# A change to a kernel

A Trainium2 kernel in raw Bass. Each change is traced through the code before it is run; then its result is given, and at the end why.

## The inputs

From the reference program:

~~~python
D_MODEL = 1024
BATCH = 1
SEQ = 256
DEPTH = 2
GRID_W = 64
CTX_LEN = 256
EPS = 1e-6
M_HEADS = 4
M_DH = D_MODEL // M_HEADS
M_WIDTH = M_HEADS * M_DH
M_CHUNK = 128
A_HEADS = 8
A_DH = D_MODEL // (2 * A_HEADS)
A_WIDTH = A_HEADS * 2 * A_DH
Q_BLOCK = 128
ROPE_BASE = 10000.0
H_WIDTH = D_MODEL
H_EMB = 33
H_FFN = 64
H_DECAY_MIN_PCT = 0.3
H_DECAY_MAX_PCT = 1.5
SHORT_CONV = 3
N_EXPERTS = 32
N_GROUPS = 4
TOPK_GROUPS = 1
TOP_K = 2
D_EXPERT = 512
MOE_BLOCK = 128
IN_SPLITS = (M_WIDTH, M_WIDTH, M_WIDTH, M_WIDTH, 4 * M_HEADS,
             A_WIDTH, A_WIDTH, A_WIDTH,
             H_WIDTH, H_WIDTH, H_WIDTH,
             3 * D_MODEL)
D_IN = sum(IN_SPLITS)
kernel_name = 'hybrid_mlstm_diffattn_hyena_moe_dit'
~~~

The reference program's inputs, by name, type and shape:

~~~text
x: float32 [1, 256, 1024]
c: float32 [1, 1024]
ctx: float32 [1, 256, 1024]
c_ctx: float32 [1024]
mod_w: float32 [2, 1024, 6144]
mod_b: float32 [2, 6144]
norm1_g: float32 [2, 1024]
norm2_g: float32 [2, 1024]
w_in: float32 [2, 1024, 13328]
merge_b: float32 [2, 3072]
m_conv_w: float32 [2, 3, 2048]
m_conv_b: float32 [2, 2048]
m_gate_b: float32 [2, 16]
m_norm_g: float32 [2, 256]
a_qnorm_g: float32 [2, 64]
a_knorm_g: float32 [2, 64]
a_lambda: float32 [2, 4, 64]
a_subln_g: float32 [2, 128]
h_conv_w: float32 [2, 3, 3072]
h_conv_b: float32 [2, 3072]
h_ffn_w1: float32 [2, 33, 64]
h_ffn_b1: float32 [2, 64]
h_ffn_w2: float32 [2, 64, 64]
h_ffn_b2: float32 [2, 64]
h_ffn_w3: float32 [2, 64, 2048]
h_freq: float32 [2, 64]
h_decay: float32 [2, 2048]
h_bias: float32 [2, 1024]
w_br_m: float32 [2, 1024, 1024]
w_br_a: float32 [2, 1024, 1024]
w_br_h: float32 [2, 1024, 1024]
w_out: float32 [2, 1024, 1024]
router_w: float32 [1024, 32]
router_b: float32 [32]
e_w1: float32 [2, 32, 1024, 512]
e_w3: float32 [2, 32, 1024, 512]
e_w2: float32 [2, 32, 512, 1024]
~~~

## The kernel

This version passes the check below. Parts that the changes do not touch are left out, as marked.

~~~python
import math
from contextlib import ExitStack, contextmanager
import numpy as np
import concourse.bass as bass
from concourse import mybir
P = 128
D = 1024
KC = D // P
SEQ = 256
NTOK = 2 * SEQ
DEPTH = 2
EPS = 1e-6
M_HEADS, M_DH = 4, 256
A_HEADS, A_DH = 8, 64
N_EXP, N_GRP, D_EXP, TOP_K = 32, 4, 512, 2
# ... lines 16 to 33 left out
C_QG, C_KG, C_SUB, C_MN = 208, 209, 210, 211
# ... lines 35 to 48 left out
class Early:
# ... lines 50 to 52 left out
    def issue(self, sp, i, dst, src):
        sp.dma_start(dst, src).then_inc(self.sems[i], 16)
# ... lines 55 to 63 left out
class Transfers:
# ... lines 65 to 67 left out
    def issue(self, sp, i, dst, src):
        sp.dma_start(dst, src).then_inc(self.sems[i], 16)
# ... lines 70 to 72 left out
class Chain:
    def __init__(self, eng, sem, base=0):
        self.eng, self.sem, self.base, self.n = eng, sem, base, 0
    def then(self, ins):
# ... lines 77 to 109 left out
def split_accumulate(pe, out, lhs, rhs, n, before=None):
# ... lines 111 to 144 left out
    t0, ns = spans(l)
# ... lines 146 to 181 left out
    for dst, src in filter_consts(K, 0)[2:4]:
        K.first.issue(act, 9, dst, src)
def load_first(sp, K):
    for dst, src in filter_consts(K, 0)[:2]:
        K.first.issue(sp, 12, dst, src)
    K.first.issue(sp, 5, K.X[:, :, :], K.A["xT"])
    for dst, src in filter_consts(K, 0)[4:6]:
# ... lines 189 to 191 left out
    for dst, src in ((K.modb, K.A["d_modb"]), (K.ident, K.A["d_ident"])):
# ... lines 193 to 199 left out
    for dst, src in constants:
# ... lines 201 to 208 left out
def stage_norm_filter(nc, K, l):
# ... lines 210 to 213 left out
    with stage(nc, *names) as (consts_in, late_consts_in, ones_set, tanh_done, silu_done, modulated, rows_copied, mod_turned, mod_step, layer_done, sin_in, sin_done,
# ... lines 215 to 232 left out
        pieces = [(tt, n) for n in (2, 3, 0, 1) for tt in range(2)]
# ... lines 234 to 240 left out
        K.mix_ahead = following = Ahead(nc, f"hyena{l}")
# ... lines 242 to 261 left out
        def _(act):
            def square():
                for k in range(KC):
                    act.activation(K.H[:, k, :], K.X[:, k, :], ACT.Square).then_inc(x_squared, 1)
# ... lines 266 to 282 left out
            act.wait_ge(chain, delta_step)
# ... lines 284 to 298 left out
            act.activation(rstd, total, ACT.Ln, scale=1.0 / D, bias=K.eps).then_inc(rooted, 1)
            act.wait_ge(rooted, 1)
            act.activation(rstd, rstd, ACT.Exp, scale=-0.5).then_inc(rooted, 1)
# ... lines 302 to 343 left out
        def _(pe):
# ... lines 345 to 399 left out
            pe.wait_ge(rooted, 1)
# ... lines 401 to 419 left out
        def _(v):
            ch = Chain(v, chain)
            def magnitudes():
                v.scalar_tensor_tensor(out=delta, in0=delta, scalar=-1.0, in1=delta, op0=ALU.mult, op1=ALU.max).then_inc(chain, 1)
# ... lines 424 to 477 left out
            v.wait_ge(rooted, 2)
# ... lines 479 to 525 left out
def stage_hyena(nc, K, l):
    t0, ns = spans(l)
# ... lines 528 to 530 left out
    with stage(nc, *names) as (tile_in0, tile_in1, tile_used, projected, centred, convolved, z_ready, z_turned,
# ... lines 532 to 537 left out
        K.merge_ahead = ahead = Ahead(nc, f"merge{l}2")
# ... lines 539 to 708 left out
        def _(v):
# ... lines 710 to 719 left out
            def convolve(ch, u, s, j):
                src, dst = seqs(projection(j, s)), seqs((x0[s], x1, vv)[j])
# ... lines 722 to 726 left out
                v.scalar_tensor_tensor(out=dst[:, :, 0:SEQ - 1], in0=src[:, :, 1:],
                                       scalar=K.cols[:, l, bass.ds(u + (C_HCW + 48 + 8 * j), 1)],
                                       in1=dst[:, :, 0:SEQ - 1], op0=ALU.mult, op1=ALU.add).then_inc(convolved, 1)
# ... lines 730 to 801 left out
    t0, ns = spans(l)
# ... lines 803 to 811 left out
        K.mix_ahead = following = Ahead(nc, f"mix{l}{branch}")
# ... lines 813 to 1025 left out
def stage_out(nc, K, l):
    t0, ns = spans(l)
    nt = ns * SEQ
    with stage(nc, "tile_in0", "tile_in1", "projected", "added", "squared", "summed", "w_rounded", "w_split", "y_rounded",
# ... lines 1030 to 1050 left out
        def _(pe):
            pe.sem_inc(added, 4 * ns)
            for u in range(KC // 2):
# ... lines 1054 to 1056 left out
                for c in range(2):
                    pe.wait_ge(added, (u * 2 + c + 1) * ns)
# ... lines 1059 to 1062 left out
            for k in range(KC):
                pe.wait_ge(squared, k + 1)
                last = pe.matmul(K.ps[:, 4, t0:], K.ones, K.H[:, k, t0:], start=(k == 0), stop=(k == KC - 1))
            last.then_inc(summed, 1)
        @block.scalar
        def _(act):
# ... lines 1069 to 1082 left out
            for u in range(KC // 2):
                for c in range(2):
                    act.wait_ge(added, (u * 2 + c + 5) * ns)
                    act.activation(K.H[:, u * 2 + c, t0:], K.X[:, u * 2 + c, t0:], ACT.Square).then_inc(squared, 1)
                if u + 2 < KC // 2:
                    weights(u + 2)
            act.wait_ge(squared, KC)
        @block.vector
        def _(v):
# ... lines 1092 to 1103 left out
            def tile(u, s):
                for c in range(2):
                    v.wait_ge(projected, u * 2 + c + 1)
                    for q in range(2 - ns, 2):
                        x = K.X[:, bass.ds(u * 2 + c, 1), q * SEQ:q * SEQ + SEQ].rearrange("p a t -> p (a t)")
                        v.scalar_tensor_tensor(out=x, in0=K.ps[:, 2 * s + c, q * SEQ - t0:q * SEQ - t0 + SEQ],
                                               scalar=K.mod[:, bass.ds(u * 2 + (48 * l + G1 + c), 1), q:q + 1].rearrange("p a b -> p (a b)"),
                                               in1=x, op0=ALU.mult, op1=ALU.add).then_inc(added, 1)
# ... lines 1112 to 1115 left out
            v.wait_ge(added, ns * (KC + 4))
def stage_attention(nc, K, l):
    t0, ns = spans(l)
# ... lines 1119 to 1122 left out
    names = ("consts_in", "tile_in0", "tile_in1", "lam_step", "lam_sum", "q_projected", "k_projected", "v_projected",
             "squared", "v_copied", "summed", "rooted", "normed", "rotated", "roped", "scored", "maxed", "exped",
             "weighted", "turned", "copied", "mixed", "o_squared", "o_summed", "o_rooted", "unit_out", "chain", "acts",
             "root_logs", "o_logs", "w_rounded", "w_split", "vt_copied", "v_turned")
    with stage(nc, *names) as (consts_in, tile_in0, tile_in1, lam_step, lam_sum, q_projected, k_projected, v_projected,
                               squared, v_copied, summed, rooted, normed, rotated, roped, scored, maxed, exped,
                               weighted, turned, copied, mixed, o_squared, o_summed, o_rooted, unit_out, chain,
                               acts, root_logs, o_logs, w_rounded, w_split, vt_copied, v_turned), nc.Block() as block:
        tile_in = [tile_in0, tile_in1]
        raw = [K.ring(s).rearrange("p (j k c) -> p j k c", j=3, k=KC) for s in range(2)]
        K.merge_ahead = ahead = Ahead(nc, f"merge{l}1")
# ... lines 1134 to 1149 left out
        lam = K.f(146, 8)
        prod = K.f(147, 2)[0:A_DH, :]
# ... lines 1152 to 1157 stand in the diff
            sp.dma_start(rope, K.A["d_rope"]).then_inc(consts_in, 16)
            def load(u, s):
# ... lines 1160 to 1167 left out
        def _(pe):
# ... lines 1169 to 1189 left out
            def project(u, j, ks, done, ahead_of=None):
                if 0 in ks:
                    pe.wait_ge(w_split, u * 3 + (j + 2))
                last = products(j, starts[j], ks, ahead_of)
# ... lines 1194 to 1202 stand in the diff
                pe.wait_ge(normed, u * 2 + 2)
                pe.wait_ge(o_rooted, u)
# ... lines 1205 to 1233 left out
            def step(u, s, first=False, more=True):
# ... lines 1235 to 1239 left out
                    o_sums(u - 1)
                v(0, 1, 2, 3)
# ... lines 1242 to 1248 stand in the diff
                        gate_products(pe, K, l, 1, ahead, 0, range(4 * n, 4 * n + 4))
                    if n == nq - 1:
                        for piece in pieces[nq:]:
# ... lines 1252 to 1275 left out
        def _(act):
# ... lines 1277 to 1294 left out
            def square(u, j):
                act.wait_ge((q_projected, k_projected)[j], u + 1)
                act.activation(sq[j][:, starts[j]:], K.ps[:, j, starts[j]:], ACT.Square).then_inc(squared, 1)
# ... lines 1298 to 1313 left out
            def o_root(u):
                act.wait_ge(o_summed, u + 1)
                act.wait_ge(unit_out, u)
                act.activation(ors[:, t0:], K.ps[:, 3, t0:], ACT.Ln, scale=1.0 / P, bias=K.eps).then_inc(o_logs, 1)
# ... lines 1318 to 1328 stand in the diff
                if more:
                    copy_v(u + 1)
# ... lines 1331 to 1335 left out
                for n in range(1, nq):
                    exps(u, n)
                    copy(u, n - 1)
                    if n == 1 and more:
                        values(u + 1, 1 - s)
# ... lines 1341 to 1350 stand in the diff
                    weights(u + 2, s, 1, q_projected)
                    weights(u + 2, s, 2, k_projected)
            for j in range(3):
# ... lines 1354 to 1361 stand in the diff
            step(0, 0, first=True)
            with act.Fori(0, KC // 2 - 2) as i:
# ... lines 1364 to 1366 left out
            step(KC - 2, 0, then=False)
# ... lines 1368 to 1370 left out
        def _(v):
# ... lines 1372 to 1391 left out
            def weights(u, s, j):
                v.wait_ge(w_rounded, u * 3 + (j + 1))
# ... lines 1394 to 1401 stand in the diff
                v.wait_ge(rotated, u + 1)
                for j in range(2):
                    lat = qk[j][s][:, SEQ:]
                    ch.then(v.tensor_tensor(tmp[j], K.ps[:, 3, j * SEQ:j * SEQ + SEQ], rope[:, 1, :], ALU.mult))
                    ch.then(v.tensor_tensor(lat, lat, rope[:, 0, :], ALU.mult))
# ... lines 1407 to 1412 left out
                for n, (q0, keys) in enumerate(qtiles):
                    v.wait_ge(scored, u * nq + n + 1)
                    ch.then(v.tensor_reduce(st[:, n, 2, :], K.ps[:, 4:6, 0:keys], AX.X, ALU.max))
# ... lines 1416 to 1420 left out
                    ch.then(v.reciprocal(st[:, n, 3, :], st[:, n, 1, :]))
                    ch.wait()
                    ch.then(v.tensor_tensor(st[:, n, 3, 1:2], st[:, n, 3, 1:2], lam[:, 3:4], ALU.mult))
# ... lines 1424 to 1427 left out
                    ch.then(v.tensor_scalar(w[n % 2][:, 0:keys], pr[n % 2][:, 0, 0:keys], st[:, n, 3, 0:1], None, ALU.mult))
# ... lines 1429 to 1431 left out
                    if n == 1 and then:
                        weights(u + 2, s, 0)
                if then:
# ... lines 1435 to 1442 left out
            unit(KC - 2, 0, then=False)
            unit(KC - 1, 1, then=False, last=True)
# ... lines 1445 to 1448 left out
def stage_mlstm(nc, K, l):
    t0, ns = spans(l)
# ... lines 1451 to 1457 left out
    with stage(nc, *names) as (raw_in0, raw_in1, w_rounded, w_split, qk_projected, centred, tapped, tanhed, qk_ready, v_projected,
# ... lines 1459 to 1475 left out
        K.merge_ahead = ahead = Ahead(nc, f"merge{l}0")
# ... lines 1477 to 1485 left out
        LAST = M_HEADS - 1
# ... lines 1487 to 1514 left out
        def _(pe):
# ... lines 1516 to 1574 left out
            def mix(h):
                for n, (t, d) in enumerate(outs):
# ... lines 1577 to 1580 left out
                    src = sources(t, d)
                    bank = K.ps[:, 4 + n % 4, 0:257]
                    accumulate(pe, bank, lambda i: W[d][:, src[i], t * P:t * P + P], lambda i: V[:, src[i], :],
                               len(src)).then_inc(summed, 1)
            def turn(h):
                pe.wait_ge(scaled, h * NT + NT)
                pe.wait_ge(tapped, min(h + 2, LAST) * 4 + 2)
# ... lines 1588 to 1609 left out
            pe.wait_ge(o_tanhed, 2 * LAST + 1)
            gate_products(pe, K, l, 0, ahead, 0, range(KC))
            turn(M_HEADS - 1)
            pe.wait_ge(unit_out, 2 * LAST)
            gate_products(pe, K, l, 0, ahead, 1, range(KC))
        @block.scalar
        def _(act):
# ... lines 1617 to 1686 left out
            def root(h):
                act.preload_act_table_set(LN_EXP)
                for i, t in enumerate(tiles):
                    act.wait_ge(normed, h * NO + 2 * i + 2)
                    act.wait_ge(squared, h * NT + i)
                    act.activation(junk, K.hs[:, t, h, :], ACT.Square, accum_out=sums[:, h, i:i + 1]).then_inc(squared, 1)
                act.wait_ge(squared, h * NT + NT)
                act.activation(sums[:, h, :], sums[:, h, :], ACT.Ln, scale=1.0 / M_DH, bias=K.eps).then_inc(root_step, 1)
                act.wait_ge(root_step, h + 1)
                act.activation(sums[:, h, :], sums[:, h, :], ACT.Exp, scale=-0.5).then_inc(rooted, 1)
# ... lines 1697 to 1707 left out
            for h in range(LAST):
                prepare(h + 1)
                act.wait_ge(summed, h * NO + NO)
# ... lines 1711 to 1724 left out
        def _(v):
# ... lines 1726 to 1763 left out
            def prepare(h, which):
                for j in which:
# ... lines 1766 to 1769 left out
                    src = K.ps[:, j, first[j]:].rearrange("p (s t) -> p s t", s=n)
                    dst = qk[j][:, j % 2, first[j]:].rearrange("p (s t) -> p s t", s=n)
# ... lines 1772 to 1776 left out
                    v.scalar_tensor_tensor(out=dst[:, :, 0:SEQ - 1], in0=src[:, :, 1:], scalar=tap(2),
                                           in1=dst[:, :, 0:SEQ - 1], op0=ALU.mult, op1=ALU.add).then_inc(tapped, 1)
# ... lines 1779 to 1783 left out
            def scale(h):
                v.wait_ge(rooted, h + 1)
# ... lines 1786 to 1834 left out
            def outputs(h):
                for n in range(0, NO, 4):
# ... lines 1837 to 1840 left out
                    v.wait_ge(summed, h * NO + n + 4)
# ... lines 1842 to 1865 left out
            for h in range(LAST):
# ... lines 1867 to 1872 left out
            gate(LAST)
            emit(M_HEADS - 2)
            split_ahead(v, K, 0, ahead, 0)
            outputs(LAST)
            scale(LAST)
            emit(LAST)
# ... lines 1879 to 1888 left out
def expert_tiles(K, l, e, s):
    up = lambda kib: K.f(kib, KC * D_EXP).rearrange("p (k f) -> p k f", k=KC)
    down = lambda kib: K.f(kib, 4 * D).rearrange("p (f d) -> p f d", f=4)
    places = (up(104 + 48 * s), up(120 + 48 * s), down(136 + 48 * s))
    return [(dst, K.A[w][l, bass.ds(e, 1)].rearrange("a p (k f) -> p (a k) f", k=k))
            for dst, w, k in zip(places, ("e_w1", "e_w3", "e_w2"), (KC, KC, 4))]
def stage_moe(nc, K, l):
    t0, ns = spans(l)
# ... lines 1897 to 1905 left out
    names = ("rooted", "scaled", "normed", "v_normed", "h_split", "slots_ready", "rows_made", "rows_copied", "diags", "w_ready", "pt_ready", "y_rounded", "y_split", "consts_in", "logits", "logits_copied", "logits_turned", "exped", "routed", "counted", "h_turned",
             "h_copied", "onehot", "gathered", "sorted_", "starts_turned", "starts_ready",
             "o_in1", "o_in3", "o_in2", "o_taken", "o_half", "o_up", "o_tanh", "o_step", "o_gated", "o_turned", "o_copied", "o_down", "o_out", "o_back", "o_stored",
             "up_in0", "up_in1", "up_in2", "up_in3", "w2_in0", "w2_in1",
             "taken", "half_up", "up", "tanh_done", "gate_step", "gated", "g_turned", "g_copied", "down_done", "y_out", "y_back", "stored",
             "y_turned", "combined", "added", "combine_step", "chain", "o_placed", "o_rounded", "o_split", "o_combined", "result_out")
    with stage(nc, *names) as (rooted, scaled, normed, v_normed, h_split, slots_ready, rows_made, rows_copied, diags, w_ready, pt_ready, y_rounded, y_split, consts_in, logits, logits_copied, logits_turned, exped, routed, counted, h_turned,
                               h_copied, onehot, gathered, sorted_, starts_turned, starts_ready,
                               o_in1, o_in3, o_in2, o_taken, o_half, o_up, o_tanh, o_step, o_gated, o_turned, o_copied, o_down, o_out, o_back, o_stored,
                               up_in0, up_in1, up_in2, up_in3, w2_in0, w2_in1,
                               taken, half_up, up, tanh_done, gate_step, gated, g_turned, g_copied, down_done, y_out, y_back, stored,
                               y_turned, combined, added, combine_step, chain, o_placed, o_rounded, o_split, o_combined, result_out):
        direct = ns == 1
        slot_at, over_at, place_of = (K.f(88 + 0.25 * i, n) for i, n in enumerate((N_EXP, 16, 1)))
        up_in = [[up_in0, up_in1], [up_in2, up_in3]]
        w2_in = [w2_in0, w2_in1]
        w1, w3, w2 = ([expert_tiles(K, l, 0, s)[i][0] for s in range(2)] for i in range(3))
# ... lines 1923 to 1944 left out
        def block_of(blocks, q):
            return next(m for m, b in enumerate(blocks + group) if b[0] + (len(blocks) - sum(x[2] for x in blocks) if m >= len(blocks) else 0) == q)
        def last_of(blocks, q):
            return max(m for m, b in enumerate(blocks) if b[0] == q)
        def load_up(sp, e, s, i):
            sp.dma_start(*expert_tiles(K, l, e, s)[i]).then_inc(up_in[s][i], 16)
        def load_down(sp, e, s):
            sp.dma_start(*expert_tiles(K, l, e, s)[2]).then_inc(w2_in[s], 16)
# ... lines 1953 to 1978 left out
        with nc.Block() as block:
# ... lines 1980 to 2094 left out
            def _(act):
                act.activation(rstd, total, ACT.Ln, scale=1.0 / D, bias=K.eps).then_inc(rooted, 1)
                act.wait_ge(rooted, 1)
                act.activation(rstd, rstd, ACT.Exp, scale=-0.5).then_inc(rooted, 1)
# ... lines 2099 to 2127 left out
            def _(v):
# ... lines 2129 to 2132 left out
                v.wait_ge(rooted, 2)
# ... lines 2134 to 2281 left out
                else:
                    do(v.tensor_copy(ints[:, START:START + 32], start[0:1, :]))
                    for i, j in enumerate((1, 4)):
# ... lines 2285 to 2291 left out
                do(v.tensor_scalar(steps, steps, cumb[:, N_EXP - 1:N_EXP], float(OVER_STEP), ALU.is_lt, ALU.mult))
# ... lines 2293 to 2295 left out
                for j, o in enumerate((first, second)):
# ... lines 2297 to 2311 left out
        if direct:
# ... lines 2313 to 2319 left out
            d_dest, w_hi, w_lo = ([tiled(K.r(kib + j, nt)) for j in range(2)] for kib in (76, 78, 80))
            w_raw = [tiled(K.f(82 + j, nt)) for j in range(2)]
            raised = lambda i: K.ps[:, i, 0:HF]
# ... lines 2323 to 2329 stand in the diff
                def _(sp):
                    def refill(k, s, freed=None):
                        for i, sem in enumerate((half_up, up, down_done)):
                            sp.wait_ge(sem, k + 1)
                            if freed is not None:
# ... lines 2335 to 2340 stand in the diff
                        refill(k, k)
                    with sp.Fori(0, (FIRST - 2 - OPEN) // 2) as i:
                        for s in range(2):
                            refill(i * 2 + (s + OPEN), s)
                    n = number(sp)
                    for sem in (half_up, up, down_done):
                        sp.wait_ge(sem, FIRST - 1)
                    for sem in (o_half, o_up, o_down):
                        sp.sem_inc(sem, 1)
                    with sp.Fori(0, over_steps) as i:
                        with sp.If(n > i * OVER_STEP):
                            for b in (i * OVER_STEP + j for j in range(OVER_STEP)):
                                e = sp.value_load(ints[0:1, bass.ds(b + OVER_E, 1)], min_val=0, max_val=N_EXP - 1)
                                for (dst, src), used, landed in zip(expert_tiles(K, l, e, 0), (o_half, o_up, o_down), (o_in1, o_in3, o_in2)):
                                    sp.wait_ge(used, b + 1)
# ... lines 2356 to 2363 stand in the diff
                    sp.wait_ge(result_out, KC // 2 * 16)
                @block.tensor
                def _(pe):
# ... lines 2367 to 2372 left out
                        return last
                    def turn(s):
# ... lines 2375 to 2382 stand in the diff
                        return last
                    def combine(s, begin=False, end=False):
                        for m in range(4):
                            for n, y in enumerate((y_hi[s], y_lo[s])):
# ... lines 2387 to 2391 left out
                    def row(r):
# ... lines 2393 to 2396 left out
                        for n, part in enumerate(parts):
                            last = pe.matmul(row_bank(r), K.ones_r, part.rearrange("p t n -> p (t n)"), start=(n == 0), stop=(n == len(parts) - 1))
                        last.then_inc(rows_made, 1)
                    def expert(k, s, first=False):
                        pe.wait_ge(taken, k + 1)
                        for i in range(2):
                            pe.wait_ge(up_in[s][i], (k - s) * 8 + 16)
                            raise_one(s, i).then_inc((half_up, up)[i], 1)
                            if first:
                                for r in (2 * i, 2 * i + 1):
                                    row(r)
                        if first:
                            pe.wait_ge(rows_copied, 4)
                        else:
                            pe.wait_ge(y_split, k)
                            combine(1 - s, begin=isinstance(k, int) and k == 1).then_inc(combined, 1)
                        pe.wait_ge(gated, k + 1)
                        turn(s).then_inc(g_turned, 1)
                        pe.wait_ge(g_copied, k + 1)
                        pe.wait_ge(w2_in[s], (k - s) * 8 + 16)
                        lower_one(s).then_inc(down_done, 1)
                    def finish(k, s, end=False):
                        pe.wait_ge(y_split, k + 1)
                        combine(s, end=end).then_inc(combined, 1)
                    for k in range(OPEN):
                        expert(k, k, first=k == 0)
                    with pe.Fori(0, (FIRST - OPEN) // 2) as i:
                        for s in range(2):
                            expert(i * 2 + (s + OPEN), s)
                    finish(FIRST - 1, 1)
                    n = number(pe)
                    with pe.Fori(0, over_steps) as i:
                        with pe.If(n > i * OVER_STEP):
                            for b in (i * OVER_STEP + j for j in range(OVER_STEP)):
# ... lines 2431 to 2437 left out
                                pe.wait_ge(o_copied, b + 1)
                                pe.wait_ge(o_in2, b * 16 + 16)
# ... lines 2440 to 2446 stand in the diff
                            pe.wait_ge(up_in[s][i], (k - s) * 8 + 16)
                            raise_one(s, i).then_inc((half_up, up)[i], 1)
                        if m:
                            finish(k - 1, 1 - s)
# ... lines 2451 to 2458 stand in the diff
                    act.preload_act_table(ACT.Exp)
                    def expert(k, s, first=False):
                        act.wait_ge(half_up, k + 1)
                        act.activation(th[s], raised(0), ACT.Tanh, scale=0.5).then_inc(tanh_done, 1)
                        if first:
                            for r in range(4):
                                act.wait_ge(rows_made, r + 1)
                                act.activation(rows[:, r, :], row_bank(r), ACT.Copy).then_inc(rows_copied, 1)
                        act.wait_ge(g_turned, k + 1)
                        act.activation(gT[s], raised(0).rearrange("p (j h t) -> p j h t", j=2, h=2), ACT.Copy).then_inc(g_copied, 1)
                        act.wait_ge(down_done, k + 1)
                        act.wait_ge(pt_ready, k + 1)
                        if first or (isinstance(k, int) and k == 1):
                            pass
                        else:
                            act.wait_ge(combined, k - 1)
                        act.activation(y_hi[s], lowered, ACT.Copy, scale=w_slot[s]).then_inc(y_rounded, 1)
                    for k in range(OPEN):
                        expert(k, k, first=k == 0)
                    with act.Fori(0, (FIRST - OPEN) // 2) as i:
                        for s in range(2):
                            expert(i * 2 + (s + OPEN), s)
                    n = number(act)
                    act.wait_ge(combined, FIRST)
                    with act.Fori(0, over_steps) as i:
                        with act.If(n > i * OVER_STEP):
                            for b in (i * OVER_STEP + j for j in range(OVER_STEP)):
# ... lines 2486 to 2490 left out
                                act.wait_ge(o_down, b + 2)
                                act.wait_ge(o_placed, b + 1)
# ... lines 2493 to 2499 stand in the diff
                    def take(k, s):
                        r = v.value_load(ints[0:1, bass.ds(k + START, 1)], min_val=0, max_val=A)
# ... lines 2502 to 2521 left out
                    def place(k, s):
                        slot = slot_at[:, bass.ds(k, 1)]
                        if not (isinstance(k, int) and k < 2):
                            v.wait_ge(combined, k - 1)
# ... lines 2526 to 2528 left out
                        if not (isinstance(k, int) and k == 0):
# ... lines 2530 to 2537 left out
                    def expert(k, s, then=True, alone=False):
                        if not alone:
                            split(k - 1, 1 - s)
                        v.wait_ge(tanh_done, k + 1)
                        v.scalar_tensor_tensor(out=part, in0=th[s], scalar=1.0, in1=raised(0), op0=ALU.add,
                                               op1=ALU.mult).then_inc(gate_step, 1)
                        place(k, s)
                        v.wait_ge(up, k + 1)
                        v.wait_ge(gate_step, k + 1)
                        v.scalar_tensor_tensor(out=g, in0=part, scalar=0.5, in1=raised(1), op0=ALU.mult,
                                               op1=ALU.mult).then_inc(gated, 1)
                        if then:
                            take(k + 2, s)
                        v.wait_ge(g_turned, k + 1)
# ... lines 2552 to 2554 left out
                    for k in range(OPEN):
                        expert(k, k, alone=k == 0)
                    with v.Fori(0, (FIRST - 2 - OPEN) // 2) as i:
                        for s in range(2):
                            expert(i * 2 + (s + OPEN), s)
                    for k in range(FIRST - 2, FIRST):
                        expert(k, k % 2, then=False)
                    split(FIRST - 1, 1)
                    v.wait_ge(combined, FIRST)
                    n = number(v)
                    v.sem_inc(o_step, 1)
                    v.sem_inc(o_combined, 1)
                    with v.Fori(0, over_steps) as i:
                        with v.If(n > i * OVER_STEP):
                            for b in (i * OVER_STEP + j for j in range(OVER_STEP)):
# ... lines 2570 to 2573 left out
                                v.wait_ge(o_combined, b + 1)
                                weigh(0, slot).then_inc(o_placed, 1)
# ... lines 2576 to 2582 left out
                                v.wait_ge(o_placed, b + 1)
                                v.wait_ge(o_rounded, b + 1)
                                mark(0, slot).then_inc(o_stored, 1)
                                v.wait_ge(o_stored, b + 1)
                                v.scalar_tensor_tensor(out=y_lo[0], in0=lowered, scalar=w_slot[0], in1=y_hi[0].bitcast(F32),
                                                       op0=ALU.mult, op1=ALU.subtract).then_inc(o_split, 1)
# ... lines 2589 to 2596 stand in the diff
                        v.scalar_tensor_tensor(out=K.X[:, d, SEQ:], in0=total_of(d), scalar=K.mod[:, 48 * l + G2 + d, 1:2],
                                               in1=K.X[:, d, SEQ:], op0=ALU.mult, op1=ALU.add).then_inc(added, 1)
                    v.wait_ge(added, KC)
# ... lines 2600 to 2606 left out
        with nc.Block() as block:
            number = lambda eng: eng.value_load(ints[0:1, OVER_N:OVER_N + 1], min_val=0, max_val=n_over)
            @block.sync
            def _(sp):
                def refill(p, s, k, block, freed=None):
                    e = sp.value_load(ints[0:1, bass.ds(block + EXPERT, 1)], min_val=0, max_val=N_EXP - 1) if EXTRAS else p + 2
                    for i, sem in enumerate((half_up, up, down_done)):
                        sp.wait_ge(sem, k + 1)
                        if freed is not None:
                            sp.wait_ge((o_half, o_up, o_down)[i], freed)
                        if i < 2:
                            load_up(sp, e, s, i)
                        else:
                            load_down(sp, e, s)
                if ns == 2:
                    load_down(sp, 1, 1)
                def refills(blocks, p, k, qs):
                    for q in qs:
                        refill(q + p, q % 2, last_of(blocks, q) + k, block_of(blocks, q + 2) + k)
# ... lines 2626 to 2630 left out
                for sem in (half_up, up, down_done):
# ... lines 2632 to 2634 left out
                with sp.Fori(0, over_steps) as i:
                    with sp.If(n > i * OVER_STEP):
                        for b in (i * OVER_STEP + j for j in range(OVER_STEP)):
                            e = sp.value_load(ints[0:1, bass.ds(b + OVER_E, 1)], min_val=0, max_val=N_EXP - 1)
                            for (dst, src), used, landed in zip(expert_tiles(K, l, e, 0), (o_half, o_up, o_down), (o_in1, o_in3, o_in2)):
                                sp.wait_ge(used, b + 1)
                                sp.dma_start(dst, src).then_inc(landed, 16)
                refill(N_EXP - 6, 0, FIRST_BLOCKS - 2, FIRST_BLOCKS, n + 1)
                refill(N_EXP - 5, 1, FIRST_BLOCKS - 1, FIRST_BLOCKS + 1)
                for m in range(2):
                    refill(N_EXP - 4 + m, m, FIRST_BLOCKS + m, FIRST_BLOCKS + m + 2)
            @block.tensor
            def _(pe):
# ... lines 2648 to 2663 left out
                def expert(k, s, p=None, first=False, rows=False, after_extra=False):
                    pe.wait_ge(taken, k + (1 if p is not None else 2))
                    for i in range(2):
                        if p is not None:
                            pe.wait_ge(up_in[s][i], (p - s) * 8 + 16)
                        raise_half(pe, s, i, range(KC)).then_inc((half_up, up)[i], 1)
                        if rows:
                            pe.wait_ge(y_out, k)
                            for r in (2 * i, 2 * i + 1):
                                row(r)
                    if rows:
                        pe.wait_ge(rows_copied, 4)
                    if not first:
                        back(k - 1, s if p is None else 1 - s, after_extra)
                    pe.wait_ge(gated, k + 1)
                    turn_gated(pe, s).then_inc(g_turned, 1)
                    pe.wait_ge(g_copied, k + 1)
                    if p is not None:
                        pe.wait_ge(w2_in[s], (p - s) * 8 + 16)
                    lower(pe, s).then_inc(down_done, 1)
# ... lines 2684 to 2717 left out
            def _(act):
                act.preload_act_table(ACT.Exp)
                def expert(e, s, with_rows=False):
                    act.wait_ge(half_up, e + 1)
                    act.activation(th[s], K.ps[:, 4 * s, 0:HF], ACT.Tanh, scale=0.5).then_inc(tanh_done, 1)
                    if with_rows:
                        for r in range(4):
                            act.wait_ge(rows_made, r + 1)
                            act.activation(rows[:, r, :], K.ps[:, (2, 6, 2, 6)[r], 0:nt], ACT.Copy).then_inc(rows_copied, 1)
                    act.wait_ge(g_turned, e + 1)
                    act.activation(gT[s], gated_turned(s), ACT.Copy).then_inc(g_copied, 1)
                    act.wait_ge(down_done, e + 1)
                    act.activation(y[s], K.ps[:, 4 * s + 2, :], ACT.Copy).then_inc(y_out, 1)
# ... lines 2731 to 2752 left out
            def _(v):
# ... lines 2754 to 2784 left out
                def expert(e, s, then=None, before=None, beside=()):
                    v.wait_ge(tanh_done, e + 1)
                    v.scalar_tensor_tensor(out=part, in0=th[s], scalar=1.0, in1=K.ps[:, 4 * s, 0:HF], op0=ALU.add,
                                           op1=ALU.mult).then_inc(gate_step, 1)
                    if beside:
                        weigh(beside)
                    v.wait_ge(up, e + 1)
                    v.wait_ge(gate_step, e + 1)
                    v.scalar_tensor_tensor(out=g, in0=part, scalar=0.5, in1=K.ps[:, 4 * s + 1, 0:HF], op0=ALU.mult,
                                           op1=ALU.mult).then_inc(gated, 1)
                    if before is not None:
                        store(e - 1, before)
                    if then is not None:
                        take(then, s)
                    v.wait_ge(g_turned, e + 1)
# ... lines 2800 to 2850 left out
        with nc.Block() as block:
# ... lines 2852 to 2860 left out
            def _(v):
                def place(c):
                    v.tensor_scalar(pt[:, c, :], rows[:, 0, :], slot_of[:, c:c + 1], None, ALU.is_equal).then_inc(combine_step, 1)
                    v.wait_ge(combine_step, c + 1)
# ... lines 2865 to 2873 left out
                for d in range(KC):
                    v.wait_ge(combined, d + 1)
                    for q in range(2 - ns, 2):
                        v.scalar_tensor_tensor(out=K.X[:, d, q * SEQ:q * SEQ + SEQ], in0=K.ps[:, 2 + d % banks, q * SEQ - t0:q * SEQ - t0 + SEQ],
                                               scalar=K.mod[:, 48 * l + G2 + d, q:q + 1], in1=K.X[:, d, q * SEQ:q * SEQ + SEQ],
                                               op0=ALU.mult, op1=ALU.add).then_inc(added, 1)
                v.wait_ge(added, KC * ns)
            @block.tensor
            def _(pe):
                def turn(c):
                    for hf in range(2):
# ... lines 2885 to 2889 left out
                        last.then_inc(y_turned, 1)
                def products(c, d):
# ... lines 2892 to 2894 left out
                    if c == SC - 1:
                        last.then_inc(combined, 1)
# ... lines 2897 to 2904 left out
                for d in range(banks, KC):
                    pe.wait_ge(added, (d - banks + 1) * ns)
# ... lines 2907 to 2909 left out
            def _(act):
                for n in range(2 * SC):
                    act.wait_ge(y_turned, n + 1)
# ... lines 2913 to 2916 left out
    K = Core(A)
# ... lines 2918 to 2931 left out
        K.f, K.r = place, rounded_at
        K.i = lambda kib, n: place(kib, n).bitcast(I32)
        K.ring = lambda s, n=3072: place(64 + 12 * s, n)
        chunked = lambda kib: K.f(kib, KC * NTOK).rearrange("p (k t) -> p k t", k=KC)
        K.X, K.H, K.Y, K.YB = chunked(0), chunked(16), chunked(32), chunked(48)
        K.dft = K.f(172, 4 * 2 * SEQ).rearrange("p (c t n) -> p c t n", c=4, t=2)
        K.spec = K.f(180, 2 * 2 * D).rearrange("p (c f n) -> p c f n", c=2, f=2)
        K.neg_m = K.f(132, 8 * NTOK).rearrange("p (r t) -> p r t", r=8)
        K.gate_cols = K.f(148, 2 * 4 * 36).rearrange("p (j t r) -> p j t r", j=2, t=4)
        K.masks = K.f(150, 2 * 2 * SEQ).rearrange("p (d b t) -> p d b t", d=2, b=2)
        K.hs = K.f(154, 4 * D).rearrange("p (t h c) -> p t h c", t=4, h=M_HEADS)
        K.og = K.YB
        K.Hhi, K.Hlo = (K.r(kib, KC * NTOK).rearrange("p (k t) -> p k t", k=KC) for kib in (16, 88))
# ... lines 2945 to 2949 left out
        before = sb("before", [P, P]); K.before = before[:, :]
# ... lines 2951 to 2963 left out
        K.ps = ps[:, :, :]
        K.early = Early(nc, 4)
        K.first = Transfers(nc, "first_in", 13)
# ... lines 2967 to 3045 left out
        for row, src in ((0, 0), (32, 8), (64, 4), (96, 12)):
# ... lines 3047 to 3089 left out
~~~

## The check

Each version is built for the chip and then run in the instruction-level simulator with its race detector on. The run must end, and the outputs must be finite and agree with the reference within bounds. A version can fail by a data race, a semaphore race, a deadlock, NaN or inf, wrong values, a read of memory that it has not written, or a refusal by the build. The simulator fills memory that was never written with NaN and refuses most reads of bytes that still belong to an earlier tile.

## Change 1, to the kernel above

~~~diff
--- before.py
+++ after.py
@@ -1152,6 +1152,7 @@
         gsub = K.f(148, 1)
         widths = (nt, NTOK)
         starts = (t0, 0)
+        sides = (0, 1) if ns == 2 else (1, 0)
         CHAIN = 4 * nq + 4
         @block.sync
         def _(sp):
@@ -1194,9 +1195,9 @@
                 if KC - 1 in ks:
                     last.then_inc(done, 1)
             def sums(u):
-                for j in range(2):
-                    pe.wait_ge(squared, u * 2 + (j + 1))
-                    if j == 0:
+                for n, j in enumerate(sides):
+                    pe.wait_ge(squared, u * 2 + (n + 1))
+                    if n == 0:
                         pe.wait_ge(exped, u * nq)
                     pe.matmul(K.ps[:, 4 + j, starts[j]:], K.group64, sq[j][:, starts[j]:], start=True, stop=True).then_inc(summed, 1)
             def rotate(u, s):
@@ -1242,7 +1243,9 @@
                 rotate(u, s)
                 v(4, 5, 6, 7)
                 score(u, s, 0)
-                pieces = [lambda: q(0, 1, 2, 3), lambda: q(4, 5, 6, 7), lambda: k(0, 1, 2, 3), lambda: k(4, 5, 6, 7)]
+                first_side, second_side = (q, k) if ns == 2 else (k, q)
+                pieces = [lambda: first_side(0, 1, 2, 3), lambda: first_side(4, 5, 6, 7),
+                          lambda: second_side(0, 1, 2, 3), lambda: second_side(4, 5, 6, 7)]
                 for n in range(nq):
                     pieces[n]()
                     if not more and n < 2:
@@ -1318,11 +1321,11 @@
                 act.wait_ge(o_logs, u + 1)
                 act.activation(ors[:, t0:], ors[:, t0:], ACT.Exp, scale=-0.5).then_inc(o_rooted, 1)
             def step(u, s, first=False, more=True, then=True):
-                for j in range(2):
-                    act.wait_ge(summed, u * 2 + j + 1)
+                for n, j in enumerate(sides):
+                    act.wait_ge(summed, u * 2 + n + 1)
                     t = slice(starts[j], NTOK)
                     act.activation(rs[j][:, t], K.ps[:, 4 + j, t], ACT.Ln, scale=1.0 / A_DH, bias=K.eps).then_inc(root_logs, 1)
-                    act.wait_ge(root_logs, u * 2 + (j + 1))
+                    act.wait_ge(root_logs, u * 2 + (n + 1))
                     act.activation(rs[j][:, t], rs[j][:, t], ACT.Exp, scale=-0.5).then_inc(rooted, 1)
                 if not first:
                     o_root(u - 1)
@@ -1341,10 +1344,10 @@
                         if then:
                             weights(u + 2, s, 0, v_projected)
                 if more:
-                    square(u + 1, 0)
+                    square(u + 1, sides[0])
                 copy(u, nq - 1)
                 if more:
-                    square(u + 1, 1)
+                    square(u + 1, sides[1])
                 act.wait_ge(mixed, u + 1)
                 act.activation(osq[:, t0:], K.ps[:, 7, t0:], ACT.Square).then_inc(o_squared, 1)
                 if more and then:
@@ -1354,8 +1357,8 @@
                 weights(0, 0, j, None)
             copy_v(0)
             weights(1, 1, 0, v_projected)
-            square(0, 0)
-            square(0, 1)
+            square(0, sides[0])
+            square(0, sides[1])
             weights(1, 1, 1, q_projected)
             weights(1, 1, 2, k_projected)
             values(0, 0)
@@ -1394,8 +1397,9 @@
                 remainder(v, W[j][1], raw[s][:, j], W[j][0]).then_inc(w_split, 1)
             def unit(u, s, first=False, then=True, last=False):
                 ch = Chain(v, chain, u * CHAIN)
-                for j, g in enumerate((C_QG, C_KG)):
-                    v.wait_ge(rooted, u * 2 + j + 1)
+                for n, j in enumerate(sides):
+                    g = (C_QG, C_KG)[j]
+                    v.wait_ge(rooted, u * 2 + n + 1)
                     t = slice(starts[j], NTOK)
                     v.scalar_tensor_tensor(out=qk[j][s][:, t], in0=K.ps[:, j, t], scalar=K.cols[:, l, g:g + 1],
                                            in1=rs[j][:, t], op0=ALU.mult, op1=ALU.mult).then_inc(normed, 1)
@@ -2323,7 +2327,8 @@
             lowered = K.ps[:, 2, :]
             total_of = lambda j: K.ps[:, 4 + j // 2, j % 2 * SEQ:j % 2 * SEQ + SEQ]
             row_bank = lambda r: K.ps[:, 2 + r % 2, 0:nt]
-            FIRST, OPEN = N_EXP - 4, 2
+            LAST, OPEN = 8, 2
+            FIRST = N_EXP - LAST
             with nc.Block() as block:
                 number = lambda eng: eng.value_load(ints[0:1, OVER_N:OVER_N + 1], min_val=0, max_val=n_over)
                 @block.sync
@@ -2335,6 +2340,10 @@
                                 sp.wait_ge((o_half, o_up, o_down)[i], freed)
                             if i < 2:
                                 load_up(sp, k + 2, s, i)
+                            elif isinstance(k, int) and k + 2 == N_EXP - 1:
+                                dst, src = expert_tiles(K, l, k + 2, s)[2]
+                                for f in (0, 2):
+                                    sp.dma_start(dst[:, f:f + 2, :], src[:, f:f + 2, :]).then_inc(w2_in[s], 16)
                             else:
                                 load_down(sp, k + 2, s)
                     for k in range(OPEN):
@@ -2356,8 +2365,8 @@
                                     sp.dma_start(dst, src).then_inc(landed, 16)
                     refill(FIRST - 2, 0, n + 1)
                     refill(FIRST - 1, 1)
-                    for m in range(2):
-                        refill(FIRST + m, m)
+                    for m in range(LAST - 2):
+                        refill(FIRST + m, m % 2)
                     for j in range(KC // 2):
                         sp.wait_ge(added, 2 * j + 2)
                         sp.dma_start(K.A["outT"][:, 2 * j:2 * j + 2, :], K.X[:, 2 * j:2 * j + 2, SEQ:]).then_inc(result_out, 16)
@@ -2375,8 +2384,8 @@
                         for j in range(2):
                             last = pe.transpose(raised(0)[:, j * P:j * P + P], g[:, j * P:j * P + P], K.ident)
                         return last
-                    def lower_one(s):
-                        for f in range(4):
+                    def lower_one(s, fs=range(4)):
+                        for f in fs:
                             for h in range(2):
                                 last = pe.matmul(lowered[h * S:h * S + S, :], gT[s][:, f % 2, f // 2, :], w2[s][:, f, h * 512:h * 512 + 512],
                                                  start=(f == 0), stop=(f == 3))
@@ -2440,7 +2449,7 @@
                                 lower_one(0).then_inc(o_down, 1)
                                 pe.wait_ge(o_split, b + 1)
                                 combine(0).then_inc(o_combined, 1)
-                    for m in range(4):
+                    for m in range(LAST):
                         k, s = FIRST + m, m % 2
                         pe.wait_ge(taken, k + 1)
                         for i in range(2):
@@ -2451,8 +2460,14 @@
                         pe.wait_ge(gated, k + 1)
                         turn(s).then_inc(g_turned, 1)
                         pe.wait_ge(g_copied, k + 1)
-                        pe.wait_ge(w2_in[s], (k - s) * 8 + 16)
-                        lower_one(s).then_inc(down_done, 1)
+                        if k == N_EXP - 1:
+                            pe.wait_ge(w2_in[s], (k - s) * 8 + 16)
+                            lower_one(s, (0, 1))
+                            pe.wait_ge(w2_in[s], (k - s) * 8 + 32)
+                            lower_one(s, (2, 3)).then_inc(down_done, 1)
+                        else:
+                            pe.wait_ge(w2_in[s], (k - s) * 8 + 16)
+                            lower_one(s).then_inc(down_done, 1)
                     finish(N_EXP - 1, 1, end=True)
                 @block.scalar
                 def _(act):
@@ -2493,7 +2508,7 @@
                                 act.wait_ge(o_combined, b + 1)
                                 act.activation(y_hi[0], lowered, ACT.Copy, scale=w_slot[0]).then_inc(o_rounded, 1)
                     act.wait_ge(o_combined, n + 1)
-                    for m in range(4):
+                    for m in range(LAST):
                         expert(FIRST + m, m % 2)
                 @block.vector
                 def _(v):
@@ -2589,8 +2604,8 @@
                     for m in range(2):
                         take(FIRST + m, m)
                     v.wait_ge(o_combined, n + 1)
-                    for m in range(4):
-                        expert(FIRST + m, m % 2, then=m < 2, alone=m == 0)
+                    for m in range(LAST):
+                        expert(FIRST + m, m % 2, then=m < LAST - 2, alone=m == 0)
                     split(N_EXP - 1, 1)
                     v.wait_ge(combined, N_EXP)
                     for d in range(KC):
~~~

### Trace

1. Hunks in the diff's order.
 - Attention setup: new tuple `sides`, (0, 1) for ns == 2 and (1, 0) for ns == 1.
 - PE `sums`: iterates over `sides`; touches `squared`, `summed`, banks 4 and 5.
 - PE `step`: `pieces` runs k before q when ns == 1; banks 0 and 1, `q_projected`, `k_projected`.
 - ACT `step` and prologue: root and square order; `root_logs`, `rooted`, `squared`, `rs`, `sq`.
 - DVE `unit`: normalisation order; `rooted`, `normed`, `qk`.
 - Direct MoE: `LAST = 8`, so FIRST goes from 28 to 24; tail loops on SP, PE, ACT and DVE lengthen.
 - SP `refill`: the w2 load of expert 31 becomes two DMAs, both on `w2_in[s]`.
 - PE: `lower_one` takes `fs`; expert 31 uses two waits, at +16 and +32.

2. Attention order, ns == 1. Do the counts of `squared` still name the right side? ACT issues `square(0, sides[0])`, side 1, then side 0. PE's n = 0 waits for `squared` 1 and reads `sq[1]`; n = 1 waits for 2 and reads `sq[0]`. For unit 3 the values are 7 and 8, in the same order. Both sides use one tuple, so each count matches its buffer.

3. Roots. `summed` u*2+1 is now bank 5 and u*2+2 is bank 4. ACT waits `summed, u * 2 + n + 1` and reads `K.ps[:, 4 + j, t]` with the same j. `root_logs` u*2+n+1 sits between Ln and Exp of that same `rs[j]`. DVE waits `rooted, u * 2 + n + 1`, then reads `rs[j]` with `g = (C_QG, C_KG)[j]`. The gain follows j and not n, so values agree. Before banks 4 and 5 are overwritten, the n == 0 wait `exped, u * nq` still comes ahead of either matmul.

4. Projection order. Can k write bank 1 too early? `rotate` runs earlier in PE's step and holds `pe.wait_ge(normed, u * 2 + 2)`, which covers DVE's reads of both banks 0 and 1. ACT's squares of unit u also read them, but `normed` follows from `rooted`, from `summed`, from `squared`. Both banks are free for either order.

5. Could the swap deadlock? The k pieces wait `w_split` u*3+3, and q waits u*3+2. DVE makes those splits for the next unit without needing the next projection. ACT's `square(u + 1, sides[0])` waits `k_projected` u+2, now the first projection done, then `copy(u, nq - 1)`, then q. In PE both q and k pieces complete by n == nq-1, in the mirror of the former order. The bodies of the `q` and `k` lambdas are left out; no printed line opposes the exchange.

6. Raw tiles. ACT's `weights(u + 2, s, 1, q_projected)` and `(…, 2, k_projected)` name each projection's own semaphore, and both follow the squares. A tile refill is thus not tied to the order of q and k.

7. Direct MoE indices with FIRST = 24. SP: k = 0, 1 by OPEN, then `(24 - 2 - 2) // 2` = 10 trips, k = 2 to 21, loading experts up to 23. It waits 23 on `half_up`, `up`, `down_done`, so experts 0 to 22 have left slot 0 before overflow uses it. Then `refill(22, 0, n + 1)`, `refill(23, 1)`, and m = 0..5 gives k = 24..29, loading 26..31. All 32 experts are loaded once, with matching parity.

8. PE and ACT: OPEN plus 11 trips of two gives k = 0..23, then the tail gives 24..31. DVE: 0, 1, ten trips to 21, then 22 and 23 without take. Takes reach 23 by k = 21; then `take(24)`, `take(25)`, and `m < 6` takes 26..31. No take is missing or doubled.

9. Tail ordering of y. For m = 1, PE's `finish(24, 0)` waits `y_split` 25 and raises `combined` to 25. ACT for k = 25 waits `combined` 24, and for k = 26 waits 25, so `y_hi[0]` is reused only after its combine. PE raises k, finishes k-1, then waits `gated` k+1; DVE's `expert` begins with `split(k - 1, 1 - s)`, whose producers are already done. `finish(31, 1, end=True)` makes `combined` 32 = N_EXP. No cycle appears in the longer tail.

10. Operands of the split load. `dst[:, f:f + 2, :]` and `src[:, f:f + 2, :]` are halves of the [P, 4, 1024] tile, for f = 0 and f = 2, disjoint and together whole. The condition is met at m = 5: k = 29, an int, s = 1, and k + 2 = 31. `lower_one(s, (0, 1))` holds the start and `(2, 3)` the stop, so the accumulation itself is sound.

11. Semaphore values on `w2_in[1]`. Experts 1, 3, ..., 29 are 15 loads, 240. Expert 31 adds 16 for the first half and 16 for the second, ending at 272. PE at k = 31 waits 30*8 + 16 = 256, reads chunks f = 0 and 1, then waits 272. Does 256 prove the first half landed?

12. SP's two calls stand in one loop:
 `for f in (0, 2): sp.dma_start(...).then_inc(w2_in[s], 16)`
 No wait lies between them, so both are in flight. The Trainium skill's DMA page says each participating engine posts its own +1, that completion is not FIFO per issuing engine, and that two in-flight DMAs sharing one semaphore let an intermediate threshold pass before the first has landed. With 9 increments from the first and 7 from the second, 256 is reached while part of chunks 0 and 1 is still old.

13. Does another wait order them? Before k = 31's lowering, PE waits `taken`, `up_in[1]`, `y_split`, `gated` and `g_copied`. `up_in` belongs to the w1 and w3 DMAs, different transfers; none covers w2's halves. The later wait of 272 is sound, but follows the reads of f = 0 and 1. The wait of 256 stays satisfiable by either DMA's increments.

14. Comparison with other groups on one semaphore: `result_out` has four DMAs, but SP waits once for the full `KC // 2 * 16`. The intermediate threshold is the new element. The other experts have one load at a time per slot, each refill behind `down_done` k+1, which follows PE's wait on the prior load.

15. Weighing. The attention swap and the tail length hold on the printed lines. The fault is the wait at 256 on `w2_in[1]`, which increments of two unordered DMAs can meet. It is present on every build of the direct stage. Its consequence would be PE reading unlanded w2 bytes, a data race, but the root is the ambiguous wait. The forecast is that the detector reports a semaphore race first.

Verdict before the run: it fails with a semaphore race (chance of passing: 6 in 100).

### Result

The version failed with a semaphore race.

~~~text
SemaphoreRace: PE (I-20969) waits for semaphore $193 w2_in1_0 >= 256, which can be met by SP (I-19863) (incremented it to 256) and also by SP (I-19864) (incremented it to 272): on hardware the wait may pass after either.
~~~

## Trying a fix

Steps 11 to 13 already found this fault: SP (I-19863) and SP (I-19864) are the two half loads, and PE (I-20969) is the wait for 256 on `w2_in1_0`. The second half needs its own semaphore, which keeps the early start that one wait for 272 would lose.

~~~diff
--- before.py
+++ after.py
@@ -1913,5 +1913,5 @@
              "up_in0", "up_in1", "up_in2", "up_in3", "w2_in0", "w2_in1",
              "taken", "half_up", "up", "tanh_done", "gate_step", "gated", "g_turned", "g_copied", "down_done", "y_out", "y_back", "stored",
-             "y_turned", "combined", "added", "combine_step", "chain", "o_placed", "o_rounded", "o_split", "o_combined", "result_out")
+             "y_turned", "combined", "added", "combine_step", "chain", "o_placed", "o_rounded", "o_split", "o_combined", "result_out", "w2_late")
     with stage(nc, *names) as (rooted, scaled, normed, v_normed, h_split, slots_ready, rows_made, rows_copied, diags, w_ready, pt_ready, y_rounded, y_split, consts_in, logits, logits_copied, logits_turned, exped, routed, counted, h_turned,
                                h_copied, onehot, gathered, sorted_, starts_turned, starts_ready,
@@ -1919,5 +1919,5 @@
                                up_in0, up_in1, up_in2, up_in3, w2_in0, w2_in1,
                                taken, half_up, up, tanh_done, gate_step, gated, g_turned, g_copied, down_done, y_out, y_back, stored,
-                               y_turned, combined, added, combine_step, chain, o_placed, o_rounded, o_split, o_combined, result_out):
+                               y_turned, combined, added, combine_step, chain, o_placed, o_rounded, o_split, o_combined, result_out, w2_late):
         direct = ns == 1
         slot_at, over_at, place_of = (K.f(88 + 0.25 * i, n) for i, n in enumerate((N_EXP, 16, 1)))
@@ -2343,6 +2343,6 @@
                             elif isinstance(k, int) and k + 2 == N_EXP - 1:
                                 dst, src = expert_tiles(K, l, k + 2, s)[2]
-                                for f in (0, 2):
-                                    sp.dma_start(dst[:, f:f + 2, :], src[:, f:f + 2, :]).then_inc(w2_in[s], 16)
+                                for f, landed in ((0, w2_in[s]), (2, w2_late)):
+                                    sp.dma_start(dst[:, f:f + 2, :], src[:, f:f + 2, :]).then_inc(landed, 16)
                             else:
                                 load_down(sp, k + 2, s)
@@ -2464,5 +2464,5 @@
                             pe.wait_ge(w2_in[s], (k - s) * 8 + 16)
                             lower_one(s, (0, 1))
-                            pe.wait_ge(w2_in[s], (k - s) * 8 + 32)
+                            pe.wait_ge(w2_late, 16)
                             lower_one(s, (2, 3)).then_inc(down_done, 1)
                         else:
~~~

`w2_in[1]` now ends at 256, its last 16 from the first half alone, and `w2_late` reaches 16 only by the second half, so each wait names one DMA. The new risks are one more semaphore in `stage`, whose body is left out, and a second fault in the attention swap or the longer tail that the first message hid. Both look small on the printed lines. Chance of passing: 84 in 100.

The patched version passed the check.

The pass confirms that `w2_late` removes the ambiguous wait, and that `stage`, whose body is left out, has room for one more semaphore; the patched version was not run on a chip. The patch cures the fault and gives up neither the early start on chunks 0 and 1 nor any other part of the change. The attention hunks and `LAST = 8` passed only together with the rest, so no run proves one alone. The printed lines show no other place to mend.

## Why change 1 failed

The deciding rule comes from the Trainium skill's DMA page: a DMA's increments come from engines that finish independently, so with two in flight on one semaphore only the full sum shows that either landed. Before the change, each `w2_in` slot had one load in flight, and its refill waited for `down_done`, after PE's wait. On a chip PE could read unlanded bytes; the page records stale data from this sharing.

The trace in hindsight. The forecast was right, and steps 11 to 13 decided it. The patched version keeps the attention order and `LAST = 8` and passes the check, which settles in the simulator the doubts of steps 4 to 9. Step 5 leaned on the left-out bodies of `q` and `k`, and said so. The data race in step 15 is a consequence of the same wait, not a second fault, and the message does not report it.

To carry over. When two DMAs increment one semaphore, such as the two parts of a split load, check every wait below their full sum. The increments that such a wait does not count must be ordered after the wait, or after the increments that it counts. Otherwise the wait does not prove that the first DMA has landed, while one wait for the full sum, or a semaphore for each DMA, does.
